# A change to a kernel

A Trainium2 kernel in raw Bass. Each change is traced through the code before it is run; then its result is given, and at the end why.

## The inputs

From the reference program:

~~~python
D_MODEL = 1024
BATCH = 1
SEQ = 1024
DEPTH = 2
DEC_BATCH = 8
DEC_SEQ = 4
PAST_LEN = 8192
PAGE_SIZE = 128
N_MIXERS = 2
BRANCH = D_MODEL
HEAD_DIM = 128
N_HEADS = BRANCH // HEAD_DIM
HEAD_DK = HEAD_DIM
HEAD_DV = HEAD_DIM
CONV_W = 3
HGRN_CHUNK = 64
N_CONV_LAYERS = (DEPTH + 1) // 2
N_HGRN_LAYERS = DEPTH // 2
RMS_EPS = 1e-6
LOG_F_FLOOR = -20.0
kernel_name = "hybrid_shortconv_hgrn2_decode_step"
_drawn_inputs = setup_inputs
def setup_inputs(seed: int = 0) -> dict:
    key = jax.random.key(seed)
    ks = jax.random.split(key, 11)
    E = BRANCH
    return {
        "x_prompt": jax.random.normal(ks[0], (BATCH, SEQ, D_MODEL), jnp.float32),
        "x_sample": jax.random.normal(ks[1], (DEC_BATCH, DEC_SEQ, D_MODEL), jnp.float32),
        "state_conv": jax.random.normal(ks[2], (N_CONV_LAYERS, DEC_BATCH, CONV_W - 1, E), jnp.float32),
        "state_hgrn": 0.5 * jax.random.normal(ks[3], (N_HGRN_LAYERS, DEC_BATCH, N_HEADS, HEAD_DK, HEAD_DV), jnp.float32),
        "norm_pre": 1.0 + 0.05 * jax.random.normal(ks[4], (DEPTH, D_MODEL), jnp.float32),
        "w_in": jax.random.normal(ks[5], (DEPTH, D_MODEL, 4 * E), jnp.float32) * D_MODEL ** -0.5,
        "conv_w": jax.random.normal(ks[6], (N_CONV_LAYERS, CONV_W, E), jnp.float32) * CONV_W ** -0.5,
        "hgrn_lb_logits": 0.5 * jax.random.normal(ks[7], (N_HGRN_LAYERS, E), jnp.float32),
        "hgrn_onorm": 1.0 + 0.05 * jax.random.normal(ks[8], (N_HGRN_LAYERS, HEAD_DV), jnp.float32),
        "w_out": jax.random.normal(ks[9], (DEPTH, E, D_MODEL), jnp.float32) * E ** -0.5,
        "norm_post": 1.0 + 0.05 * jax.random.normal(ks[10], (DEPTH, D_MODEL), jnp.float32),
    }
def setup_inputs(seed=0):
    import zlib
    import numpy as np
    out = dict(_drawn_inputs(seed))
    spreads = {}
    factors = {}
    for name, (base, spread) in spreads.items():
        noise = np.random.default_rng([zlib.crc32(name.encode()), seed]).standard_normal(out[name].shape)
        drawn = base * np.exp(spread * noise) if base else spread * noise
        out[name] = __import__('jax').numpy.asarray(drawn.astype(out[name].dtype))
    for name, factor in factors.items():
        out[name] = (out[name] * factor).astype(out[name].dtype)
    return out
~~~

## The kernel

This version passes the check below. Parts that the changes do not touch are left out, as marked.

~~~python
from contextlib import ExitStack
import concourse.bass as bass
from concourse import mybir
F32 = mybir.dt.float32
F32R = mybir.dt.float32r
U8 = mybir.dt.uint8
ALU = mybir.AluOpType
ACT = mybir.ActivationFunctionType
AX = mybir.AxisListType
P = 128
HP = P // 2
D = 1024
KT = D // P
NP = 1024
NB, NS = 8, 4
NSAMP = NB * NS
T = NP + NSAMP
CH = T // 3
# ... lines 19 to 27 left out
MASKED = (8, 16)
TT = CK + 1
# ... lines 30 to 32 left out
HT, QT = T // 2, T // 4
NQ = 4
KH = KT // 2
# ... lines 36 to 40 left out
class Events:
    def __init__(self, sem, names, last=None):
        self.sem, self.names = sem, list(names)
        self.index = {n: k for k, n in enumerate(self.names)}
        self.last = {n: k for k, n in enumerate(last)} if last else self.index
        self.cursor = 0
    def now(self, name):
        round_, k = divmod(self.cursor, len(self.names))
        index = self.last if round_ >= WRITTEN - 1 else self.index
        assert index[name] == k, (name, k)
        self.cursor += 1
        return self.sem
    def many(self, *names):
        for n in names:
            self.now(n)
        return self.sem, len(names)
    def at(self, round_, name):
        index = self.last if isinstance(round_, int) and round_ == KT - 1 else self.index
        return round_ * len(self.names) + index[name] + 1
def build(nc, x_prompt, x_sample, state_conv, state_hgrn, norm_pre, w_in, conv_w, lb_logits, onorm,
          w_out, norm_post, y_prompt, y_sample, conv_p, conv_s, hgrn_p, hgrn_s):
    ctx = ExitStack()
    with ctx:
        def sb(name, shape, dt=F32):
            return ctx.enter_context(nc.sbuf_tensor(name, shape, dt))
        def sem(name):
            return ctx.enter_context(nc.semaphore(name))
        REG = 2 * KT * T
        SLOT = 2 * KH * HT
        reg_a = sb("reg_a", [P, REG], F32R)
        reg_b_at = nc.sbuf_base
        reg_b = sb("reg_b", [P, REG], F32R)
        ARENA = 11800
        arena_at = nc.sbuf_base
        arena = sb("arena", [P, ARENA])
# ... lines 76 to 84 left out
        B_OP = {"m1": operand(reg_a, 0), "m2": operand(reg_a, 1), "m6": operand(reg_a, 2), "m7": operand(reg_a, 3),
                "m5": operand(reg_b, 0), "m4": operand(reg_b, 1), "m3": operand(reg_b, 2)}
        o_raw = nc.alloc_sbuf_tensor_at("o_raw", [P, KT * T], F32, offset=reg_b_at + 4 * 3 * SLOT)
        h_raw = o_raw[:, :].rearrange("p (k t) -> p k t", k=KT)
        def wout_tile(reg, m):
            if m < 2:
                return [wsplit[:, m, i].rearrange("p k c -> p (k c)") for i in range(2)]
            at = 2 * (m - 2) * D
            return [reg[:, at + i * D:at + (i + 1) * D] for i in range(2)]
        ident = sb("ident", [P, P])
        cst = sb("cst", [P, 65])
        PRE, POST, CW, LBL, ONRM = 0, 2 * KT, 4 * KT, 7 * KT, 8 * KT
# ... lines 97 to 101 left out
        bmask = sb("bmask", [P, NB])
        small = sb("small", [P, 48])
        class Plan:
            def __init__(self, at=0):
                self.at = at
            def take(self, n):
                self.at += n
                assert self.at <= ARENA, self.at
                return arena[:, self.at - n:self.at]
        pl = Plan(SLOT)
        c_st = pl.take(KT * 2 * NB)
        c_last = pl.take(KT * 18)
# ... lines 114 to 121 stand in the diff
        pl = Plan(WORK)
        UL = 2 + NP
        c_u = pl.take(UL + NB * (NS + 2))
        c_acc = pl.take(T)
        c_m1 = pl.take(HT)
        c_gate = pl.take(T)
        c_w = pl.take(3)
        c_s3 = pl.take(KH * P)
        RING = 3 * 2 * KH * P
        ring_at = ARENA - RING
        pl.take(ring_at - pl.at)
        ring = pl.take(RING)
        LAST_P = 2 * KT
        last_s, last_p = ring[:, 0:P], ring[0:LAST_P, P:2 * P]
        w_ring = nc.alloc_sbuf_tensor_at("w_ring", [P, RING], F32R, offset=arena_at + 4 * ring_at)
        def w_block(name):
            i = PRODUCTS.index(name)
            n = 2 * KH * P
# ... lines 140 to 143 left out
            v = v.rearrange("p (s k c) -> p s k c", s=2, k=KH)
            return [v[:, s] for s in range(2)]
        A11, A12, A21, A22 = wraw[:, 1, 0:KH], wraw[:, 1, KH:], wraw[:, 0, 0:KH], wraw[:, 0, KH:]
        S3 = c_s3.rearrange("p (k c) -> p k c", k=KH)
        A_RAW = {"m1": A11, "m2": A12, "m6": A11, "m7": S3, "m5": A21, "m4": A22, "m3": A12}
        pl = Plan()
# ... lines 150 to 174 left out
        def rows_at(at):
            return arena[:, at:at + D]
        o_x = [rows_at(i * D) for i in range(3)]
        o_n = [rows_at((3 + i) * D) for i in range(2)]
        o_t = rows_at(5 * D + 224 + T)
        o_g = rows_at(8 * T + 64)
        o_tr = [rows_at(8 * T + 64 + (1 + i) * D) for i in range(2)]
        assert 8 * T + 64 + 3 * D <= ARENA
        def raw_tile(ap):
            return ap.rearrange("p (k c) -> p k c", k=KT)
        out1_top = nc.alloc_sbuf_tensor_at("w_out1_raw", [P, 4 * D], F32, offset=reg_b_at + 4 * 3 * SLOT)
        OUT1_RAW = (wraw[:, 0], wraw[:, 1], *[raw_tile(out1_top[:, i * D:(i + 1) * D]) for i in range(4)],
                    raw_tile(rows_at(5 * D)), raw_tile(rows_at(5 * D + 224 + T + D)))
        TOP_A = 12 * D
        out2_top = nc.alloc_sbuf_tensor_at("w_out2_raw", [P, 4 * D + 2 * QD], F32, offset=reg_b_at - 4 * REG + 4 * TOP_A)
        OUT2_AGAIN = (*[raw_tile(out2_top[:, i * D:(i + 1) * D]) for i in range(4)], *[raw_tile(r) for r in o_tr],
                      wraw[:, 0], wraw[:, 1])
        smp_o = sb("smp_o", [P, KT * NSAMP])
        smp_x = (arena[:, 6 * D:6 * D + QD], out2_top[:, 4 * D:4 * D + QD])
        smp_g = (o_tr[1][:, 0:QD], out2_top[:, 4 * D + QD:])
        smp_h = o_tr[1][:, QD:2 * QD]
        smp_t, smp_n = r_tt[:, 0:QD], r_tt[:, QD:2 * QD]
        same_row = r_os
        def o_part(i, half):
            rows = (wraw[:, 0].rearrange("p k c -> p (k c)"), wraw[:, 1].rearrange("p k c -> p (k c)"), r_q, r_vr)[i]
# ... lines 200 to 207 stand in the diff
        proj_done = sem("proj_done")
        bank_free = [sem(f"bank_free{i}") for i in range(4)]
        pool_ev = Events(sem("pool_ev"), ["id0", "id"] + [f"m{m}{s}" for m in MASKED for s in "abc"]
# ... lines 211 to 220 stand in the diff
        eps_set = sem("eps_set")
        K_PE, K_DVE, K_ACT = sem("const_pe"), sem("const_dve"), sem("const_act")
        F_ACT = Events(sem("first_act"), [f"g{q}" for q in range(NQ)])
        F_DVE = Events(sem("first_dve"), ["st", "cw", "a0", "a1", "a2", "last", "o"])
        W_HI = Events(sem("block_hi"), PRODUCTS)
        W_LO = Events(sem("block_lo"), ["s3", "s1", "m1", "m2", "s2", "s4", "m6", "m7", "m5", "m4", "m3"])
        M_PE = Events(sem("block_product"), [f"{m}{q}" for m in PRODUCTS for q in range(2)])
        C_ACT = Events(sem("conv_act"), [f"{s}{side}{q}" for side in "ab" for s in ("m1", "u2", "m7") for q in range(2)]
                       + ["g1", "g0"])
        PAIR = [f"c{x}{{}}{q}" for x in ("11", "22", "21") for q in range(2)]
        C_DVE = Events(sem("conv_dve"), [n.format("a") for n in PAIR] + ["u0", "u10", "u11", "st", "cw", "a0", "a1", "a2", "last"]
                       + [n.format("b") for n in PAIR[0:2]] + ["acc0"] + [n.format("b") for n in PAIR[2:]])
        O_DVE = Events(sem("conv_out_dve"), ["acc10", "acc11", "oz", "o"])
# ... lines 234 to 236 left out
        A_PO = Events(sem("out_act"), ["s0", "s1", "sd1", "sq", "sd2"])
        V_PO = Events(sem("out_dve"), ["t0", "ms", "t1", "rs", "x1", "rs2", "xn"])
        P_TR = Events(sem("turn_pe"), ["ta", "tb"])
        V_TR = Events(sem("turn_dve"), ["ga", "gb", "lo"])
        A_TR = Events(sem("turn_act"), ["hi"])
        A_P2 = Events(sem("out2_act"), ["s0", "s1", "sd1"])
        V_P2 = Events(sem("out2_dve"), ["t0", "ms", "t1", "rs", "x"])
        first_half_x = sem("first_half_x")
        Q_PE = [Events(sem("sample_pe"), ["y", "n1", "n2", "tr"]), Events(sem("sample2_pe"), ["y", "n1"])]
        Q_ACT = [Events(sem("sample_act"), ["sq", "sd", "sq2", "sd2", "hi"]), Events(sem("sample2_act"), ["sq", "sd"])]
        Q_DVE = [Events(sem("sample_dve"), ["t", "rs", "x", "rs2", "xn", "g", "lo"]),
                 Events(sem("sample2_dve"), ["t", "rs", "x"])]
# ... lines 249 to 253 left out
        V_Y = Events(sem("out2_sum"), ["y0", "y1"])
        q_sig, z_sig = sem("q_sig"), sem("z_sig")
        PR = Events(sem("rec_pe"), ["vt", "kst", "dg", "L8", "os", "us", "L16", "L64", "L32", "kt", "u", "o0", "o1"],
# ... lines 257 to 259 left out
        VR = Events(sem("rec_dve"), GATED + ["u2", "w4", "u4", "qb", "k3c", "kl", "as", "w8", "u8", "w16", "u16", "am", "w32", "c8",
# ... lines 261 to 263 left out
        AR = Events(sem("rec_act"), ["gc", "vh", "vt", "sv", "kts", "qr", "kr", "os", "sqs", "q32", "k32", "kt", "sq0", "sq1", "sd"],
# ... lines 265 to 267 left out
        E_ACT = Events(sem("last_head_act"), ["fa", "k", "qc"])
# ... lines 269 to 291 left out
        OUT_RAW = (wraw[:, 0], wraw[:, 1], *[r[:, 0:D].rearrange("p (k c) -> p k c", k=KT) for r in (r_q, r_vr, r_f)],
                   wraw[:, 0], wraw[:, 1], r_q[:, 0:D].rearrange("p (k c) -> p k c", k=KT))
# ... lines 294 to 300 left out
        def store_sample(engine, q):
            cols, own = quarter(q)
            engine.dma_start(y_sample.rearrange("b s d -> (b s) d")[:, cols], smp_x[1][own, :]).then_inc(smp_out, 16)
        VALUE_BANK = 3
        FIRST = ((0, 0), (0, 1), (1, 0), (1, 1), (0, 2), (1, 2), (2, 0), (2, 1), (2, 2))
        block = ctx.enter_context(nc.Block())
        @block.sync
        def _(sp):
            def load_w(n, src, slot, half, guard=True):
                if guard:
                    sp.wait_ge(w_lo, n - 1)
                sp.dma_start(wraw[:, slot], src).then_inc(w_in_s[slot], 16)
# ... lines 313 to 333 stand in the diff
            def load_pair(n, side, first=False):
                p = 2 * n + side
                for slot, t in ((0, 1 + 2 * side), (1, 2 * side)):
                    src = wsrc(w_in[0], n * P + (P + COL0[t]))
                    if first:
                        sp.wait_ge(w_lo, 3 + slot)
                    else:
                        sp.wait_ge(W_LO.sem, W_LO.at(p - 1, ("m4", "m3")[slot]))
# ... lines 342 to 352 left out
            def load_x(i):
                if i >= 3:
                    sp.wait_ge(V_PO.sem, V_PO.at(i - 3, "xn"))
# ... lines 356 to 359 left out
            for k in range(KT):
                if k < 2:
                    sp.wait_ge(W_LO.sem, W_LO.at(LASTP, ("m4", "m3")[k]))
# ... lines 363 to 368 left out
            for q in range(4):
                cols, own = quarter(q)
                sp.dma_start(smp_x[0][own, :], sample_x_rows(x_sample)[:, cols]).then_inc(smp_x_in[0], 16)
                sp.dma_start(smp_g[0][own, :], norm_post[0:1, cols].broadcast_to([NSAMP, QD])).then_inc(smp_g_in[0], 16)
# ... lines 373 to 377 left out
            sp.dma_start(o_g, norm_post[0:1, :].broadcast_to([P, D])).then_inc(g_in, 16)
            QC, FC, VC, ZC = 0, D, 2 * D, 3 * D
            for i in range(CK):
                if i == 0:
# ... lines 382 to 387 left out
                    for q in range(4):
                        cols, own = quarter(q)
                        sp.dma_start(x1_dram[NP:T, cols], smp_x[0][own, :]).then_inc(smp_kept, 16)
# ... lines 391 to 418 left out
            for q in range(4):
                cols, own = quarter(q)
# ... lines 421 to 464 left out
        def _(pool):
            pool.memset(ident[:, :], 0.0).then_inc(pool_ev.now("id0"), 1)
            pool.wait_ge(pool_ev.sem, pool_ev.at(0, "id0"))
            pool.affine_select(out=ident[:, :], in_=ident[:, :], compare_op=ALU.not_equal, fill=1.0, base=0,
                               pattern=[[-1, P]], channel_multiplier=1).then_inc(pool_ev.now("id"), 1)
            for i, m in enumerate(MASKED):
# ... lines 471 to 473 left out
                pool.memset(scr, 1.0).then_inc(pool_ev.now(f"m{m}a"), 1)
                pool.wait_ge(pool_ev.sem, pool_ev.at(0, f"m{m}a"))
                pool.affine_select(out=v, in_=v, compare_op=ALU.is_ge, fill=0.0, base=0,
                                   pattern=[[-2 * m, nb], [0, m]], channel_multiplier=1).then_inc(pool_ev.now(f"m{m}b"), 1)
                pool.wait_ge(pool_ev.sem, pool_ev.at(0, f"m{m}b"))
                pool.affine_select(out=v, in_=v, compare_op=ALU.is_ge, fill=0.0, base=m - 1,
                                   pattern=[[2 * m, nb], [0, m]], channel_multiplier=-1).then_inc(pool_ev.now(f"m{m}c"), 1)
            for g in range(3):
                own = bmask[g * NSAMP:(g + 1) * NSAMP, :]
                pool.memset(own, 1.0).then_inc(pool_ev.now(f"b{g}a"), 1)
                pool.wait_ge(pool_ev.sem, pool_ev.at(0, f"b{g}a"))
                pool.affine_select(out=own, in_=own, compare_op=ALU.is_ge, fill=0.0, base=0,
                                   pattern=[[-NS, NB]], channel_multiplier=1).then_inc(pool_ev.now(f"b{g}b"), 1)
                pool.wait_ge(pool_ev.sem, pool_ev.at(0, f"b{g}b"))
                pool.affine_select(out=own, in_=own, compare_op=ALU.is_ge, fill=0.0, base=NS - 1,
                                   pattern=[[NS, NB]], channel_multiplier=-1).then_inc(pool_ev.now(f"b{g}c"), 1)
            pool.wait_ge(pool_ev.sem, pool_ev.at(0, "b2c"))
            for scr, n, blk, ev in ((st_m8, P, B8, "d"), (st_m4[0:NSAMP, :], NSAMP, B4, "e")):
                pool.memset(scr, 1.0).then_inc(pool_ev.now(ev + "0"), 1)
                pool.wait_ge(pool_ev.sem, pool_ev.at(0, ev + "0"))
                v = scr.rearrange("p (b r) -> p b r", r=blk)
                pool.affine_select(out=v, in_=v, compare_op=ALU.is_ge, fill=0.0, base=0,
                                   pattern=[[-blk, n // blk], [0, blk]], channel_multiplier=1).then_inc(pool_ev.now(ev + "1"), 1)
                pool.wait_ge(pool_ev.sem, pool_ev.at(0, ev + "1"))
                pool.affine_select(out=v, in_=v, compare_op=ALU.is_ge, fill=0.0, base=0,
                                   pattern=[[blk, n // blk], [1, blk]], channel_multiplier=-1).then_inc(pool_ev.now(ev + "2"), 1)
            pool.memset(r_qb[:, :], 0.0).then_inc(pool_ev.now("qb0"), 1)
            pool.memset(r_as[:, :], 0.0).then_inc(pool_ev.now("as0"), 1)
# ... lines 502 to 504 left out
                    pool.wait_ge(ot_done, h)
                ones = arena[:, 0:2 * T].rearrange("p (g b n) -> p g b n", g=2, n=B8)[:, :, :, B4 - 1]
                pool.memset(ones, 1.0).then_inc(pool_one, 1)
                pool.wait_ge(VR.sem, VR.at(h, "kq"))
                pool.memset(r_am, 0.0).then_inc(am_zero, 1)
            for h in range(KT):
                set_places(h)
# ... lines 512 to 527 stand in the diff
                pe.wait_ge(S_DN.sem, S_DN.at(i, "xn"))
                if i >= 2:
                    pe.wait_ge(S_DT.sem, S_DT.at(i - 2, "tb"))
# ... lines 531 to 538 stand in the diff
                for k in range(KT):
                    rhs = [s[:, k, c * CH:(c + 1) * CH] for s in src]
                    for i, (wi, hi) in enumerate(((0, 0), (1, 0), (0, 1))):
                        mm = nc.tensor.matmul(bank[b][:, 0:CH], w[wi][:, k, :], rhs[hi],
                                              start=(k == 0 and i == 0), stop=(k == KT - 1 and i == 2))
                mm.then_inc(proj_done, 1)
            def slot(i):
                return [wsplit[:, i, 0], wsplit[:, i, 1]]
            def first_group(g):
# ... lines 548 to 575 stand in the diff
                w = w_block(name)
                for q in range(2):
                    guards(q)
                    for k in range(KH):
                        for i, (wi, hi) in enumerate(((0, 0), (1, 0), (0, 1))):
                            mm = nc.tensor.matmul(bank[banks[q]][:, 0:QT], w[wi][:, k, :],
                                                  B_OP[name][hi][:, k, q * QT:(q + 1) * QT],
                                                  start=(start and k == 0 and i == 0),
                                                  stop=(k == KH - 1 and i == 2), skip_group_check=not start)
                    mm.then_inc(M_PE.now(f"{name}{q}"), 1)
            def pair_products(j, side, first=False):
# ... lines 587 to 589 left out
                def x_free(q):
# ... lines 591 to 595 left out
                    elif side == 0:
                        if q:
                            pe.wait_ge(bank_free[3], emptied(NQ))
                    else:
                        pe.wait_ge(bank_free[q], emptied(NQ))
                def y_free(q):
# ... lines 602 to 605 left out
                    else:
                        pe.wait_ge(bank_free[2], emptied(NQ))
# ... lines 608 to 616 left out
                block_product(p, "m6", X, False, lambda q: pe.wait_ge(C_ACT.sem, C_ACT.at(j - 1, f"m1{s}{q}")))
# ... lines 618 to 623 left out
                block_product(p, "m4", Z_BANKS, False, lambda q: pe.wait_ge(C_ACT.sem, C_ACT.at(j - 1, f"m7{s}{q}")))
                block_product(p, "m3", X, False, lambda q: pe.wait_ge(C_DVE.sem, C_DVE.at(j - 1, f"c22{s}{q}")))
# ... lines 626 to 632 left out
            nc.tensor.transpose(bank[6][:, 0:P], c_last[:, LAST_P:], ident[:, :]).then_inc(tail_pe, 1)
            nc.tensor.transpose(bank[7][0:LAST_P, 0:P], c_last[:, 0:LAST_P], ident[:, :]).then_inc(tail_pe, 1)
            o0 = planes(reg_a)
            def sample_products(layer, b, raws):
                for k in range(KT):
                    for q in range(4):
                        cols, own = quarter(q)
# ... lines 640 to 656 left out
            def turn_rows(i):
                r = rows_of(i)
                pe.wait_ge(V_PO.sem, V_PO.at(i, "xn"))
# ... lines 660 to 663 left out
                for half, name in enumerate(("ta", "tb")):
                    for k in range(4):
                        kk = half * 4 + k
# ... lines 667 to 700 left out
            pe.wait_ge(Q_DVE[0].sem, Q_DVE[0].at(0, "xn"))
# ... lines 702 to 719 left out
            def level(h, m, b, keys_of=r_K, queries_of=r_Q, packed=None):
                b = bank[b]
                if m >= 32:
                    for c in range(CK):
                        rows, cols = slice(c % 2 * HP, (c % 2 + 1) * HP), slice(c * HP, (c + 1) * HP)
# ... lines 725 to 728 left out
                        dst = cols if packed is None else slice(packed + c // 2 * HP, packed + (c // 2 + 1) * HP)
# ... lines 730 to 773 left out
            def rec(h, s, last, final=False):
# ... lines 775 to 828 left out
                elif s == 10:
                    pe.wait_ge(VR.sem, VR.at(h, f"s{CK - 1}"))
                    for c in range(CK):
                        dst = bank[3 + c // 4][:, tokens(c % 4)]
# ... lines 833 to 844 left out
                    pe.wait_ge(V_TR.sem, V_TR.at((2, 5, 7)[c], "lo"))
                    if c == NCH - 1:
                        pe.wait_ge(Q_DVE[0].sem, Q_DVE[0].at(0, "lo"))
# ... lines 848 to 937 left out
            for n, i in enumerate(ORDER2):
# ... lines 939 to 952 left out
                if n == 0:
                    pe.wait_ge(o_lo, KT)
                    pe.wait_ge(w_lo, NW3 + KT)
# ... lines 956 to 959 left out
            sample_norm(1, 2 * (SAMPLE2 % 4) + 1, 0, "n1", "sq")
        @block.scalar
        def _(act):
            A = nc.scalar.activation
            def split_hi(s, half, used, dst=None):
                act.wait_ge(w_in_s[s], (half + LOADED2) * 16)
                act.wait_ge(proj_done, used)
# ... lines 967 to 976 stand in the diff
                  scale=1.0 / D).then_inc(S_AN.now("sd"), 1)
            def first_hi(t):
                act.wait_ge(w_in_s[t % 2], 16 * (t // 2 + 1))
                if t >= 2:
# ... lines 981 to 991 stand in the diff
                b = (0, 2)[q % 2]
                a, e = q * QT, min((q + 1) * QT, NP)
                ins = A(c_u[:, 2 + a:2 + e], bank[b][:, 0:e - a], ACT.Copy)
                if q == NQ - 1:
                    ins = A(us[:, :, 2:], bank[b][:, e - a:QT].rearrange("p (b s) -> p b s", b=NB), ACT.Copy)
# ... lines 997 to 1018 stand in the diff
            def sums_hi(name, event, dst):
                act.wait_ge(T_DVE.sem, T_DVE.at(0, event))
                kk, tt = {"t1": (0, 0), "t3": (0, 1), "t2": (1, 1), "t4": (1, 0)}[event]
                if event == "t4":
                    act.wait_ge(proj_done, 4 * NQ)
                A(B_OP[dst][0], h_raw[:, kk * KH:(kk + 1) * KH, tt * HT:(tt + 1) * HT],
                  ACT.Copy).then_inc(T_ACT.now(name), 1)
            def block_hi(p, name, first=False):
                if name == "m1":
                    act.wait_ge(w_in_s[1], 16 * p + 48)
                elif name == "m4":
                    act.wait_ge(w_in_s[0], 16 * p + 48)
                elif name in ("m6", "m7", "m5", "m3"):
                    act.wait_ge(W_LO.sem, W_LO.at(p, {"m6": "s2", "m7": "s3", "m5": "s1", "m3": "s4"}[name]))
                if not first:
                    act.wait_ge(M_PE.sem, M_PE.at(p - 1, f"{name}1"))
                elif name in ("m1", "m2"):
                    act.wait_ge(proj_done, 3 * NQ)
                elif name in ("m6", "m7"):
                    act.wait_ge(proj_done, 4 * NQ)
                A(w_block(name)[0], A_RAW[name], ACT.Copy).then_inc(W_HI.now(name), 1)
            first_hi(2)
            sums_hi("h5", "t1", "m5")
            sums_hi("h7", "t3", "m7")
            first_hi(3)
# ... lines 1044 to 1046 left out
            for q in range(NQ):
                act.wait_ge(proj_done, 3 * NQ + q + 1)
                A(c_gate[:, q * QT:(q + 1) * QT], bank[J0_BANK[q]][:, 0:QT], ACT.Sigmoid).then_inc(F_ACT.now(f"g{q}"), 1)
            for name in PRODUCTS[2:]:
                block_hi(0, name, True)
            def move(j, what, s, banks, product, dst, guard):
                p = 2 * j - 2 + "ab".index(s)
                for q in range(2):
# ... lines 1055 to 1057 left out
                    A(dst[:, q * QT:(q + 1) * QT], bank[banks[q]][:, 0:QT], ACT.Copy).then_inc(C_ACT.now(f"{what}{s}{q}"), 1)
# ... lines 1059 to 1162 left out
                    act.wait_ge(P_TR.sem, P_TR.at(i - 2, "tb"))
# ... lines 1164 to 1172 left out
            def evac(kind, c, done, h, b=None):
                act.wait_ge(proj_done, done)
                src = bank[c if b is None else b][:, 0:CH]
                cols = slice(c * CH, (c + 1) * CH)
# ... lines 1177 to 1236 left out
            def move32(h):
                act.wait_ge(PR.sem, PR.at(h, "L32"))
                for odd in range(2):
                    for two in range(2):
                        at, first = odd * HP + two * 32, two * HP
                        dst = r_am[first:first + 32, :].rearrange("p (c two t) -> p c two t", two=2, t=P)
# ... lines 1243 to 1245 left out
            def move_wide(h):
                act.wait_ge(PR.sem, PR.at(h, "L32"))
                act.wait_ge(VR.sem, VR.at(h, "c16"))
                for odd in range(2):
                    for two in range(2):
                        at, first = odd * HP + two * 32, two * HP
                        dst = r_am[first:first + 32, :].rearrange("p (c two t) -> p c two t", two=2, t=P)
                        src = bank[4][at:at + 32, 0:256].rearrange("p (c t) -> p c t", t=HP)
                        A(dst[:, :, odd, first + 32:first + 64], src[:, :, two * 32:two * 32 + 32], ACT.Copy)
                for odd in range(2):
                    dst = r_am[0:HP, :].rearrange("p (c two t) -> p c two t", two=2, t=P)
# ... lines 1257 to 1278 left out
                        act.wait_ge(V_TR.sem, V_TR.at(CK - 1, "lo"))
# ... lines 1280 to 1337 left out
                    act.wait_ge(V_TR.sem, V_TR.at(CK - 1, "lo"))
# ... lines 1339 to 1358 left out
            def split_out(k):
                act.wait_ge(*OUT_LANDED[k])
                act.wait_ge(proj_done, G_OUT2 if k else G_OUT2 - 3)
                A(wout_tile(reg_a, k)[0].rearrange("p (k c) -> p k c", k=KT), OUT_RAW[k], ACT.Copy).then_inc(w_hi, 1)
            act.wait_ge(VR.sem, VR.at(KT - 1, "lb"))
            for c in range(NCH):
                act.wait_ge(bank_free[c], emptied(bank_use(NW2) + 3 + 4 * (KT - 1)))
# ... lines 1366 to 1368 left out
            A(r_Q, r_q, ACT.Copy).then_inc(E_ACT.now("qc"), 1)
# ... lines 1370 to 1385 left out
            act.wait_ge(w_lo, NW3 + KT)
# ... lines 1387 to 1416 left out
                store_sample(act, q)
        @block.vector
        def _(dve):
            V = nc.vector
            def split_lo(count, s, dst=None, hi=None):
                dve.wait_ge(w_hi, count)
                d, h = (wsplit[:, s, 1], wsplit[:, s, 0]) if dst is None else (dst, hi)
# ... lines 1424 to 1451 stand in the diff
                dve.wait_ge(proj_done, 2 * q + 2)
                dve.wait_ge(bank_free[2 * q % 4], emptied(2 * q // 4 + 1))
                b = J0_BANK[(2 * q + 1) % 4]
                a, e = q * QT, min((q + 1) * QT, NP)
                ins = V.tensor_tensor(c_u[:, 2 + a:2 + e], c_u[:, 2 + a:2 + e], bank[b][:, 0:e - a], ALU.mult)
                if q == NQ - 1:
                    ins = V.tensor_tensor(us[:, :, 2:], us[:, :, 2:], bank[b][:, e - a:QT].rearrange("p (b s) -> p b s", b=NB),
                                          ALU.mult)
                ins.then_inc(bank_free[(2 * q + 1) % 4], 1)
            def first_lo(t):
# ... lines 1462 to 1492 stand in the diff
                V.tensor_copy(masks[m][:, :], st_ms[:, 64 * i:64 * i + 64])
            V.tensor_copy(mask8[:, :], st_m8)
            V.tensor_copy(mask4[:, :], st_m4[0:NSAMP, :])
            V.memset(c_u[:, 0:2], 0.0)
            def taps(j, ev, round_):
                V.tensor_copy(us[:, :, 0:2], c_st[:, bass.ds(j * 2 * NB, 2 * NB)]
                              .rearrange("p (b w) -> p b w", b=NB)).then_inc(ev.now("st"), 1)
                for w in range(3):
                    ins = V.tensor_copy(c_w[:, w:w + 1], cst[:, bass.ds(j + CW + w * KT, 1)])
# ... lines 1502 to 1504 left out
                V.tensor_scalar(accs, us[:, :, 0:NS], c_w[:, 0:1], None, ALU.mult).then_inc(ev.now("a0"), 1)
                for w in (1, 2):
# ... lines 1507 to 1509 left out
                    V.scalar_tensor_tensor(accs, us[:, :, w:w + NS], c_w[:, w:w + 1], accs, ALU.mult,
                                           ALU.add).then_inc(ev.now(f"a{w}"), 1)
                V.tensor_copy(c_last[:, bass.ds(j * 2, 2)], c_u[:, NP:NP + 2])
                V.tensor_copy(c_last[:, bass.ds(j * 16 + LAST_P, 16)].rearrange("p (b w) -> p b w", b=NB),
                              us[:, :, NS:]).then_inc(ev.now("last"), 1)
            B11, B12 = h_raw[:, 0:KH, 0:HT], h_raw[:, 0:KH, HT:]
            B21, B22 = h_raw[:, KH:, 0:HT], h_raw[:, KH:, HT:]
            def sums_lo(name, hi_name, src, dst):
                dve.wait_ge(T_ACT.sem, T_ACT.at(0, hi_name))
                V.tensor_tensor(B_OP[dst][1], src, B_OP[dst][0].bitcast(F32), ALU.subtract).then_inc(T_DVE.now(name), 1)
            def block_sums(p, *names):
                for name in names:
# ... lines 1522 to 1528 left out
                    elif name == "s2":
                        dve.wait_ge(W_LO.sem, W_LO.at(p, "m2"))
# ... lines 1531 to 1535 left out
            def block_lo(p, *names):
                for name in names:
                    dve.wait_ge(W_HI.sem, W_HI.at(p, name))
                    hi, lo = w_block(name)
                    V.tensor_tensor(lo, A_RAW[name], hi.bitcast(F32), ALU.subtract).then_inc(W_LO.now(name), 1)
# ... lines 1541 to 1543 left out
            V.tensor_tensor(B11, B12, B11, ALU.subtract).then_inc(T_DVE.now("t1"), 1)
            dve.wait_ge(T_DVE.sem, T_DVE.at(0, "t1"))
            V.tensor_tensor(B12, B22, B12, ALU.subtract).then_inc(T_DVE.now("t3"), 1)
            for c in (1, 3):
                dve.wait_ge(bank_free[c], emptied(2))
# ... lines 1549 to 1551 left out
            for q in range(NQ):
                dve.wait_ge(proj_done, 2 * NQ + q + 1)
                cols = slice(q * QT, (q + 1) * QT)
                V.tensor_tensor(c_acc[:, cols], bank[J0_BANK[q]][:, 0:QT], c_acc[:, cols], ALU.mult).then_inc(bank_free[q], 1)
            dve.wait_ge(T_DVE.sem, T_DVE.at(0, "t3"))
            V.tensor_tensor(B22, B22, B11, ALU.subtract).then_inc(T_DVE.now("t2"), 1)
            def first_gate(q):
                dve.wait_ge(F_ACT.sem, F_ACT.at(0, f"g{q}"))
                cols = slice(q * QT, (q + 1) * QT)
# ... lines 1561 to 1579 left out
            def combine(j, what, s, moved, product, banks, dst, src):
                p = 2 * j - 2 + "ab".index(s)
                for q in range(2):
                    dve.wait_ge(C_ACT.sem, C_ACT.at(j - 1, f"{moved}{s}{q}"))
                    dve.wait_ge(M_PE.sem, M_PE.at(p, f"{product}{q}"))
                    cols = slice(q * QT, (q + 1) * QT)
                    V.tensor_tensor(dst[:, cols], src[:, cols], bank[banks[q]][:, 0:QT],
                                    ALU.add).then_inc(C_DVE.now(f"{what}{s}{q}"), 1)
            def conv_o_lo(k):
                dve.wait_ge(oc_hi, k + 1)
                hi, lo = planes(reg_a)
                V.tensor_tensor(lo[:, k, 0:NP], o_raw[:, k * T:k * T + NP], hi[:, k, 0:NP].bitcast(F32),
                                ALU.subtract).then_inc(oc_lo, 1)
            def out_lo(k):
                hi, lo = [w.rearrange("p (k c) -> p k c", k=KT) for w in wout_tile(reg_b, k)]
                dve.wait_ge(w_hi, NW1 + k + 1)
                V.tensor_tensor(lo, OUT1_RAW[k], hi.bitcast(F32), ALU.subtract).then_inc(w_lo, 1)
            def last_half(j):
                for q in range(2):
                    dve.wait_ge(M_PE.sem, M_PE.at(2 * j - 1, f"m3{q}"))
                    cols = slice(HT + q * QT, HT + (q + 1) * QT)
# ... lines 1601 to 1699 left out
                    V.tensor_scalar(smp_n, smp_x[0], small[:, 46:47], None, ALU.mult).then_inc(ev.now("xn"), 1)
# ... lines 1701 to 1708 left out
                    dve.wait_ge(Q_ACT[0].sem, Q_ACT[0].at(0, "hi"))
# ... lines 1710 to 1729 left out
            def turned(i):
                r = rows_of(i)
                dst = o_tr[i % 2].rearrange("p (k t) -> p k t", k=KT)
                if i >= 2:
                    dve.wait_ge(A_TR.sem, A_TR.at(i - 2, "hi"))
                    dve.wait_ge(V_TR.sem, V_TR.at(i - 2, "lo"))
# ... lines 1736 to 1744 left out
                dve.wait_ge(A_TR.sem, A_TR.at(i, "hi"))
# ... lines 1746 to 1780 left out
            def pairs(ap, m):
# ... lines 1782 to 1805 left out
            def masked(m, b):
                dst = r_am.rearrange("p (c b two r) -> p c b two r", c=CK, two=2, r=m)[:, :, :, 1, :]
# ... lines 1808 to 1897 left out
            def out2_lo(k):
                hi, lo = [w.rearrange("p (k c) -> p k c", k=KT) for w in wout_tile(reg_a, k)]
                dve.wait_ge(w_hi, NW3 + k + 1)
                V.tensor_tensor(lo, OUT_RAW[k], hi.bitcast(F32), ALU.subtract).then_inc(w_lo, 1)
            def rec(h, s, last, final=False):
# ... lines 1903 to 1975 left out
                elif s == 7 and final:
# ... lines 1977 to 1983 left out
                    dst = r_am[0:HP, :].rearrange("p (c two t) -> p c two t", two=2, t=P)[:, :, :, HP:]
# ... lines 1985 to 1992 left out
                elif s == 9:
                    dve.wait_ge(PR.sem, PR.at(h, "u"))
                    dve.wait_ge(s0_out, h * 16 + 16)
                    for c in range(CK):
                        cols = slice(c * P, (c + 1) * P)
# ... lines 1998 to 2020 left out
            def evac(kind, c, j):
                sig, buf = (q_sig, r_q) if kind == "q" else (z_sig, r_g)
                cols = slice(c * CH, (c + 1) * CH)
# ... lines 2024 to 2090 left out
~~~

## The check

Each version is built for the chip and then run in the instruction-level simulator with its race detector on. The run must end, and the outputs must be finite and agree with the reference within bounds. A version can fail by a data race, a semaphore race, a deadlock, NaN or inf, wrong values, a read of memory that it has not written, or a refusal by the build. The simulator fills memory that was never written with NaN and refuses most reads of bytes that still belong to an earlier tile.

## Change 1, to the kernel above

~~~diff
--- before.py
+++ after.py
@@ -114,8 +114,10 @@
         WORK = pl.at
         st_row = pl.take(D)
         st_vec = pl.take(P)
-        st_x = [pl.take(D) for _ in range(3)]
-        st_n = [pl.take(D) for _ in range(2)]
+        first_x = nc.alloc_sbuf_tensor_at("first_x", [P, KT * D], F32, offset=reg_b_at - 4 * REG + 4 * 2 * SLOT)
+        st_x = [*[first_x[:, i * D:(i + 1) * D] for i in range(KT)], pl.take(D)]
+        st_d = [pl.take(P) for _ in range(2)]
+        SCALED = 4
         st_lb = pl.take(4 * KT).rearrange("p (a k) -> p a k", a=4)
         st_ms = pl.take(len(MASKED) * 64)
         st_m8, st_m4 = pl.take(P), pl.take(NSAMP)
@@ -200,8 +202,8 @@
             return rows[:, half * HALF:(half + 1) * HALF]
         bank = [ctx.enter_context(nc.psum_tensor(f"bank{i}", [P, 512], F32)) for i in range(8)]
         x1_dram = nc.dram_tensor("x1_scratch", (T, D), F32, kind="Internal").ap()
-        x_in = [sem(f"x_in{i}") for i in range(3)]
-        vec_in, cst_in = sem("vec_in"), sem("cst_in")
+        x_in = [sem(f"x_in{i}") for i in range(TT)]
+        pre_in, vec_in, cst_in = sem("norm_pre_in"), sem("vec_in"), sem("cst_in")
         w_in_s = [sem(f"w_loaded{i}") for i in range(2)]
         w_hi, w_lo = sem("w_hi"), sem("w_lo")
         out_in_q, out_in_v, out_in_f = sem("w_out_in_q"), sem("w_out_in_v"), sem("w_out_in_f")
@@ -211,10 +213,10 @@
                          + [f"b{g}{s}" for g in range(3) for s in "abc"]
                          + ["d0", "d1", "d2", "e0", "e1", "e2", "qb0", "as0"])
         S_AN = Events(sem("start_act_norm"), ["sq", "sd"])
-        S_AT = Events(sem("start_act_split"), ["hi"])
+        S_AT = Events(sem("start_act_split"), ["hi0", "hi1"])
         S_DN = Events(sem("start_dve_norm"), ["rs", "xn"])
         S_DT = Events(sem("start_dve_split"), ["ta", "tb"])
-        S_LO = Events(sem("start_dve_lo"), ["lo"])
+        S_LO = Events(sem("start_dve_lo"), ["lo0", "lo1"])
         T_DVE = Events(sem("sums_dve"), ["t1", "t3", "t2", "l7", "l6", "l5", "t4", "l4"])
         T_ACT = Events(sem("sums_act"), ["h5", "h7", "h6", "h4"])
         S_PE = Events(sem("start_pe"), ["ta", "tb"])
@@ -313,21 +315,21 @@
             def load_input(i):
                 r = rows_of(i)
                 src = x_prompt[0, i * P:(i + 1) * P, :] if i < 8 else x_sample.rearrange("b s d -> (b s) d")
-                sp.dma_start(st_x[i % 3][0:r, :], src).then_inc(x_in[i % 3], 16)
-            load_input(0)
-            for src, row, n in ((norm_pre, PRE, 2), (norm_post, POST, 2), (conv_w[0], CW, 3), (lb_logits, LBL, 1)):
-                sp.dma_start(st_vec[row:row + n * KT, :], src.rearrange("l (k p) -> (l k) p", p=P)).then_inc(vec_in, 16)
-            sp.dma_start(st_vec[ONRM:ONRM + 1, :], onorm).then_inc(vec_in, 16)
-            sp.dma_start(st_row[0:2 * NB, :], state_conv[0].rearrange("b w c -> (b w) c")).then_inc(cst_in, 16)
-            for i in range(9):
-                if i >= 3:
-                    sp.wait_ge(S_DN.sem, S_DN.at(i - 3, "xn"))
-                if i:
-                    load_input(i)
-                if i == 3:
+                sp.dma_start(st_x[i][0:r, :], src).then_inc(x_in[i], 16)
+            def load_vector(src, row, n, done):
+                sp.dma_start(st_vec[row:row + n * KT, :], src.rearrange("l (k p) -> (l k) p", p=P)).then_inc(done, 16)
+            for i in range(TT):
+                load_input(i)
+                if i == 0:
+                    load_vector(norm_pre, PRE, 2, pre_in)
+                if i == 2:
                     load_w(0, wsrc(w_in[0], 0), 0, 0, False)
                 if i == 4:
                     load_w(1, wsrc(w_in[0], 2 * D), 1, 0, False)
+            for src, row, n in ((norm_post, POST, 2), (conv_w[0], CW, 3), (lb_logits, LBL, 1)):
+                load_vector(src, row, n, vec_in)
+            sp.dma_start(st_vec[ONRM:ONRM + 1, :], onorm).then_inc(vec_in, 16)
+            sp.dma_start(st_row[0:2 * NB, :], state_conv[0].rearrange("b w c -> (b w) c")).then_inc(cst_in, 16)
             COL0 = (0, 2 * D, D, 3 * D)
             for t in (2, 3):
                 load_w(t, wsrc(w_in[0], COL0[t]), t % 2, 1)
@@ -512,16 +514,17 @@
         @block.tensor
         def _(pe):
             pe.wait_ge(pool_ev.sem, pool_ev.at(0, "id"))
-            pe.wait_ge(vec_in, 5 * 16)
-            nc.tensor.transpose(bank[7][:, 0:65], st_vec[0:65, :], ident[0:65, 0:65]).then_inc(K_PE, 1)
-            pe.wait_ge(cst_in, 16)
-            for k in range(KT):
-                mm = nc.tensor.transpose(bank[6][:, k * 16:(k + 1) * 16], st_row[0:16, k * P:(k + 1) * P],
-                                         ident[0:16, 0:16])
-                if k < NQ:
-                    mm.then_inc(bank_free[k], 1)
-            mm.then_inc(K_PE, 1)
-            pe.wait_ge(K_DVE, 2)
+            pe.wait_ge(pre_in, 16)
+            nc.tensor.transpose(bank[7][:, 0:2 * KT], st_vec[0:2 * KT, :], ident[0:2 * KT, 0:2 * KT]).then_inc(K_PE, 1)
+            def turn_constants():
+                pe.wait_ge(vec_in, 4 * 16)
+                pe.wait_ge(cst_in, 16)
+                pe.wait_ge(S_DT.sem, S_DT.at(7, "tb"))
+                nc.tensor.transpose(bank[6][:, 0:65], st_vec[0:65, :], ident[0:65, 0:65])
+                for k in range(KT):
+                    mm = nc.tensor.transpose(bank[6][:, P + k * 16:P + (k + 1) * 16], st_row[0:16, k * P:(k + 1) * P],
+                                             ident[0:16, 0:16])
+                mm.then_inc(K_PE, 1)
             pairs = ((3, 4), (5, 6))
             def turn_input(i):
                 r = rows_of(i)
@@ -531,8 +534,13 @@
                 for half in range(2):
                     for k in range(4):
                         kk = half * 4 + k
-                        mm = nc.tensor.transpose(bank[pairs[i % 2][half]][:, k * P:k * P + r],
-                                                 st_n[i % 2][0:r, kk * P:(kk + 1) * P], ident[0:r, 0:r])
+                        dst, src = bank[pairs[i % 2][half]][:, k * P:k * P + r], st_x[i][0:r, kk * P:(kk + 1) * P]
+                        if i < SCALED:
+                            mm = nc.tensor.matmul(dst, src, st_d[i % 2][:, :], start=True, stop=True)
+                        else:
+                            mm = nc.tensor.transpose(dst, src, ident[0:r, 0:r])
+                        if i == 0 and k < 2:
+                            mm.then_inc(bank_free[2 * half + k], 1)
                     mm.then_inc(S_PE.now("ta" if half == 0 else "tb"), 1)
             def group(b, w, src, c, use):
                 pe.wait_ge(bank_free[c], emptied(use))
@@ -548,28 +556,31 @@
                 t, q = (g % 2, g // 2) if g < 2 * NQ else (g // NQ, g % NQ)
                 b = J0_BANK[g % 4]
                 pe.wait_ge(bank_free[g % 4], emptied(g // 4))
-                pe.wait_ge(w_lo, t + 1)
-                pe.wait_ge(S_LO.sem, S_LO.at(q, "lo"))
+                pe.wait_ge(w_hi, t + 1)
                 w = slot(t % 2)
                 cols = slice(q % 2 * QT, (q % 2 + 1) * QT)
-                for k in range(KT):
-                    src = B_OP[(("m1", "m4"), ("m2", "m3"))[k // KH][q // 2]]
-                    for i, (wi, hi) in enumerate(((0, 0), (1, 0), (0, 1))):
+                for i, (wi, hi) in enumerate(((0, 0), (1, 0), (0, 1))):
+                    for k in range(KT):
+                        if i == 0 and k % KH == 0:
+                            pe.wait_ge(S_AT.sem, S_AT.at(q, f"hi{k // KH}"))
+                        elif i == 1 and k == 0:
+                            pe.wait_ge(w_lo, t + 1)
+                        elif i == 2 and k % KH == 0:
+                            pe.wait_ge(S_LO.sem, S_LO.at(q, f"lo{k // KH}"))
+                        src = B_OP[(("m1", "m4"), ("m2", "m3"))[k // KH][q // 2]]
                         mm = nc.tensor.matmul(bank[b][:, 0:QT], w[wi][:, k, :], src[hi][:, k % KH, cols],
                                               start=(k == 0 and i == 0), stop=(k == KT - 1 and i == 2))
                 mm.then_inc(proj_done, 1)
-            def keep_busy(n):
-                for k in range(n):
-                    nc.tensor.transpose(bank[0][:, 0:P], ident[:, :], ident[:, :])
-            BETWEEN = {2: 12, 3: 8, 4: 8}
-            START = {4: 0, 5: 1, 6: 2, 7: 3, 8: 4}
+            START = {3: (0,), 4: (1,), 6: (2, 3), 7: (4,)}
             for i in range(TT):
                 turn_input(i)
-                if i in BETWEEN:
-                    keep_busy(BETWEEN[i])
-                if i in START:
-                    first_group(START[i])
+                for g in START.get(i, ()):
+                    if g == 3:
+                        pe.wait_ge(K_DVE, 1)
+                    first_group(g)
             for g in range(5, 4 * NQ):
+                if g == 6:
+                    turn_constants()
                 first_group(g)
             def block_product(p, name, banks, start, guards):
                 pe.wait_ge(W_LO.sem, W_LO.at(p, name))
@@ -967,10 +978,10 @@
                 A(wsplit[:, s, 0] if dst is None else dst, wraw[:, s], ACT.Copy).then_inc(w_hi, 1)
             def normalise(i):
                 r = P if i < 8 else NSAMP
-                act.wait_ge(x_in[i % 3], 16 * (i // 3 + 1))
+                act.wait_ge(x_in[i], 16)
                 if i:
                     act.wait_ge(S_AN.sem, S_AN.at(i - 1, "sq"))
-                A(reg_b[0:r, 0:D], st_x[i % 3][0:r, :], ACT.Square,
+                A(reg_b[0:r, 0:D], st_x[i][0:r, :], ACT.Square,
                   accum_out=small[0:r, i:i + 1]).then_inc(S_AN.now("sq"), 1)
                 act.wait_ge(S_AN.sem, S_AN.at(i, "sq"))
                 A(small[0:r, 16 + i:17 + i], small[0:r, i:i + 1], ACT.Sqrt, bias=eps[0:r, :],
@@ -981,11 +992,10 @@
                     act.wait_ge(proj_done, 2 * NQ - 1 + t % 2)
                 A(wsplit[:, t % 2, 0], wraw[:, t % 2], ACT.Copy).then_inc(w_hi, 1)
             def token_hi(q):
-                act.wait_ge(S_DT.sem, S_DT.at((2, 4, 6, 8)[q], "tb"))
                 for kk in range(2):
-                    ins = A(B_OP[(("m1", "m4"), ("m2", "m3"))[kk][q // 2]][0][:, :, q % 2 * QT:(q % 2 + 1) * QT],
-                            h_raw[:, kk * KH:(kk + 1) * KH, q * QT:(q + 1) * QT], ACT.Copy)
-                ins.then_inc(S_AT.now("hi"), 1)
+                    act.wait_ge(S_DT.sem, S_DT.at((2, 4, 6, 8)[q], ("ta", "tb")[kk]))
+                    A(B_OP[(("m1", "m4"), ("m2", "m3"))[kk][q // 2]][0][:, :, q % 2 * QT:(q % 2 + 1) * QT],
+                      h_raw[:, kk * KH:(kk + 1) * KH, q * QT:(q + 1) * QT], ACT.Copy).then_inc(S_AT.now(f"hi{kk}"), 1)
             us = c_u[:, UL:].rearrange("p (b s) -> p b s", b=NB)
             def first_v(q):
                 act.wait_ge(proj_done, 2 * q + 1)
@@ -997,22 +1007,23 @@
                 ins.then_inc(bank_free[b], 1)
             act.wait_ge(eps_set, 1)
             A(small[:, 47:48], eps[:, :], ACT.Sqrt)
-            normalise(0)
-            normalise(1)
-            for i in range(9):
-                if i + 2 < TT:
-                    normalise(i + 2)
-                if i == 1:
-                    first_hi(0)
-                if i == 3:
-                    first_hi(1)
-                if i in (2, 4, 6, 8):
-                    token_hi(i // 2 - 1)
-                if i == 6:
-                    first_v(0)
-                if i == 8:
-                    first_v(1)
-            act.wait_ge(K_DVE, 3)
+            for i in range(3):
+                normalise(i)
+            first_hi(0)
+            normalise(3)
+            normalise(4)
+            token_hi(0)
+            first_hi(1)
+            normalise(5)
+            normalise(6)
+            first_v(0)
+            token_hi(1)
+            normalise(7)
+            normalise(8)
+            token_hi(2)
+            first_v(1)
+            token_hi(3)
+            act.wait_ge(K_DVE, 4)
             A(st_lb[:, 1], st_lb[:, 0], ACT.Exp).then_inc(K_ACT, 1)
             first_v(2)
             first_v(3)
@@ -1424,28 +1435,33 @@
                 V.tensor_tensor(d, wraw[:, s], h.bitcast(F32), ALU.subtract).then_inc(w_lo, 1)
             V.memset(eps[:, :], EPS).then_inc(eps_set, 1)
             dve.wait_ge(K_PE, 1)
-            V.tensor_copy(cst[:, :], bank[7][:, 0:65]).then_inc(K_DVE, 1)
-            dve.wait_ge(K_PE, 2)
-            V.tensor_copy(c_st, bank[6][:, 0:KT * 16]).then_inc(K_DVE, 1)
-            dve.wait_ge(K_DVE, 2)
-            V.tensor_tensor(st_lb[:, 0], cst[:, LBL:LBL + KT], cst[:, LBL:LBL + KT], ALU.subtract).then_inc(K_DVE, 1)
+            V.tensor_copy(cst[:, 0:2 * KT], bank[7][:, 0:2 * KT]).then_inc(K_DVE, 1)
+            def constants():
+                dve.wait_ge(K_PE, 2)
+                V.tensor_copy(cst[:, 2 * KT:], bank[6][:, 2 * KT:65]).then_inc(K_DVE, 1)
+                V.tensor_copy(c_st, bank[6][:, P:P + KT * 16]).then_inc(K_DVE, 1)
+                dve.wait_ge(K_DVE, 2)
+                V.tensor_tensor(st_lb[:, 0], cst[:, LBL:LBL + KT], cst[:, LBL:LBL + KT], ALU.subtract).then_inc(K_DVE, 1)
             def normalise(i):
                 r = P if i < 8 else NSAMP
                 dve.wait_ge(S_AN.sem, S_AN.at(i, "sd"))
                 V.reciprocal(small[0:r, 32 + i:33 + i], small[0:r, 16 + i:17 + i]).then_inc(S_DN.now("rs"), 1)
                 dve.wait_ge(S_DN.sem, S_DN.at(i, "rs"))
-                if i >= 2:
-                    dve.wait_ge(S_PE.sem, S_PE.at(i - 2, "tb"))
-                V.tensor_scalar(st_n[i % 2][0:r, :], st_x[i % 3][0:r, :], small[0:r, 32 + i:33 + i], None,
-                                ALU.mult).then_inc(S_DN.now("xn"), 1)
+                if i < SCALED:
+                    if i >= 2:
+                        dve.wait_ge(S_PE.sem, S_PE.at(i - 2, "tb"))
+                    V.tensor_scalar(st_d[i % 2][:, :], ident[:, :], small[:, 32 + i:33 + i], None,
+                                    ALU.mult).then_inc(S_DN.now("xn"), 1)
+                else:
+                    V.tensor_scalar(st_x[i][0:r, :], st_x[i][0:r, :], small[0:r, 32 + i:33 + i], None,
+                                    ALU.mult).then_inc(S_DN.now("xn"), 1)
             def token_lo(q):
-                dve.wait_ge(S_AT.sem, S_AT.at(q, "hi"))
                 cols = slice(q % 2 * QT, (q % 2 + 1) * QT)
                 for kk in range(2):
+                    dve.wait_ge(S_AT.sem, S_AT.at(q, f"hi{kk}"))
                     op = B_OP[(("m1", "m4"), ("m2", "m3"))[kk][q // 2]]
-                    ins = V.tensor_tensor(op[1][:, :, cols], h_raw[:, kk * KH:(kk + 1) * KH, q * QT:(q + 1) * QT],
-                                          op[0][:, :, cols].bitcast(F32), ALU.subtract)
-                ins.then_inc(S_LO.now("lo"), 1)
+                    V.tensor_tensor(op[1][:, :, cols], h_raw[:, kk * KH:(kk + 1) * KH, q * QT:(q + 1) * QT],
+                                    op[0][:, :, cols].bitcast(F32), ALU.subtract).then_inc(S_LO.now(f"lo{kk}"), 1)
             us = c_u[:, UL:].rearrange("p (b s) -> p b s", b=NB)
             accs = c_acc[:, NP:].rearrange("p (b s) -> p b s", b=NB)
             def first_u(q):
@@ -1462,31 +1478,49 @@
                 dve.wait_ge(w_hi, t + 1)
                 V.tensor_tensor(wsplit[:, t % 2, 1], wraw[:, t % 2], wsplit[:, t % 2, 0].bitcast(F32),
                                 ALU.subtract).then_inc(w_lo, 1)
-            normalise(0)
-            for i in range(9):
+            def scale_turned(i):
                 r = P if i < 8 else NSAMP
-                if i < 8:
-                    normalise(i + 1)
                 for half, name in enumerate(("ta", "tb")):
                     dve.wait_ge(S_PE.sem, S_PE.at(i, name))
                     src = bank[((3, 4), (5, 6))[i % 2][half]][:, :].rearrange("p (k t) -> p k t", k=4)[:, :, 0:r]
                     g = cst[:, PRE + 4 * half:PRE + 4 * half + 4].unsqueeze(2).broadcast_to([P, 4, r])
                     V.tensor_tensor(h_raw[:, 4 * half:4 * half + 4, i * P:i * P + r], src, g, ALU.mult).then_inc(S_DT.now(name), 1)
-                if i in (2, 4):
-                    first_lo(i // 2 - 1)
-                if i in (3, 5, 7):
-                    token_lo(i // 2 - 1)
-                if i == 8:
-                    first_u(0)
+            dve.wait_ge(pool_ev.sem, pool_ev.at(0, "id"))
+            normalise(0)
+            normalise(1)
+            dve.wait_ge(K_DVE, 1)
+            scale_turned(0)
+            normalise(2)
+            scale_turned(1)
+            first_lo(0)
+            normalise(3)
+            scale_turned(2)
+            normalise(4)
+            token_lo(0)
+            first_lo(1)
+            normalise(5)
+            scale_turned(3)
+            scale_turned(4)
+            normalise(6)
+            token_lo(1)
+            scale_turned(5)
+            scale_turned(6)
+            normalise(7)
+            normalise(8)
+            first_u(0)
+            token_lo(2)
+            scale_turned(7)
+            scale_turned(8)
+            first_u(1)
             token_lo(3)
-            first_u(1)
+            constants()
             dve.wait_ge(K_ACT, 1)
             V.reciprocal(st_lb[:, 2], st_lb[:, 1]).then_inc(K_DVE, 1)
-            dve.wait_ge(K_DVE, 4)
+            dve.wait_ge(K_DVE, 5)
             V.tensor_tensor(st_lb[:, 3], st_lb[:, 1], st_lb[:, 2], ALU.mult).then_inc(K_DVE, 1)
-            dve.wait_ge(K_DVE, 5)
+            dve.wait_ge(K_DVE, 6)
             V.tensor_tensor(lb[:, 0], st_lb[:, 3], st_lb[:, 3], ALU.subtract).then_inc(K_DVE, 1)
-            dve.wait_ge(K_DVE, 6)
+            dve.wait_ge(K_DVE, 7)
             V.tensor_scalar(lb[:, 1], lb[:, 0], -1.0, 1.0, ALU.mult, ALU.add).then_inc(K_DVE, 1)
             dve.wait_ge(pool_ev.sem, pool_ev.at(0, "as0"))
             for i, m in enumerate(MASKED):
~~~

### Trace

1. The hunks in order.
 - Arena plan: `st_x` moves to `first_x` over reg_a, except its ninth entry. `st_n` goes and `st_d` (2 x P) comes. The later `st_*` offsets shift down.
 - Semaphores: `x_in` grows to TT entries, `pre_in` is new, and `S_AT`/`S_LO` get two events per round.
 - SP: no wait between input loads. `norm_pre` is loaded early; the other vectors and `st_row` are loaded last.
 - PE: the first constant transpose covers 16 rows. The rest moves to `turn_constants()` at g == 6, in bank 6. `bank_free` is primed from `turn_input(0)`. Tiles 0 to 3 use matmul with a diagonal. `first_group` loops by part, then by k.
 - ACT: `normalise`, `token_hi` and the order change, and the `K_DVE` wait becomes 4.
 - DVE: `constants()`, diagonal scaling, half-wise `token_lo`, a new order, and `K_DVE` counts raised by one.

2. Does `first_x` fit and stay clear? SLOT = 2*4*528 = 4224, and reg_a holds 16896 floats. `first_x` takes 8448 to 16640, which is slots 2 and 3 (m6, m7). The start phase writes m1 and m2 (reg_a slots 0, 1) and m4 and m3 (reg_b slots 1, 2). The Square dump goes to reg_b[0:1024], slot 0. The printed `h7` write to m7 waits for `t3`. DVE issues that after `scale_turned(8)`, which waited for `S_PE` of all nine tiles. This closes.

3. Is the diagonal matmul right? For i < 4, r = 128. lhsT is `st_x[i][0:128, kk*128...]` and rhs is `st_d`. The result is x.T @ diag(rs), the scaled transpose, FP32 on both sides. Each has start=True, and nothing accumulates in those banks, so clearing the bits does no harm. `st_d[i % 2]` is rewritten only after `S_PE.at(i - 2, "tb")`. DVE waits for `id` before reading `ident`. For i >= 4 scaling is in place, and PE waits for `xn`. ACT's Square read of the same tile precedes `sd`, which DVE waits for. This closes.

4. Are the bank counts intact? `2 * half + k` with k < 2 gives 0, 1, 2, 3, one increment each, as before. k = 3 carries the `S_PE` increment, so no instruction carries both. Group 3 adds a wait on `K_DVE` 1, after the bank 7 copy. That fits a J0_BANK entry of 7, though its definition is left out.

5. Does bank 6 collide? `turn_constants` waits for `S_DT.at(7, "tb")`. Tile 7 is odd, so its second half was the last use of bank 6, and tile 8 uses banks 3 and 4. Columns 0 to 64 and 128 to 255 are disjoint. DVE reads after `K_PE` 2. The bank is clear.

6. Do the `K_DVE` numbers hold? Norm_pre copy gives 1, the rest of cst 2, `c_st` 3, the subtract 4, the reciprocal 5, the product 6, lb[0] 7, lb[1] 8. The subtract waits for 2, which covers LBL columns 56 to 63. ACT waits for 4 before Exp, and later waits are 5, 6 and 7. All match. Any consumer in left-out lines cannot be checked.

7. Does the new order stall? Group 0 needs `hi0`, `hi1`, `lo0`, `lo1` of round 0. ACT issues these after normalise(4); DVE after `scale_turned(2)` and normalise(4). Group 0 comes after turn_input(3), which needs `xn` 3, earlier on DVE. turn_input(4) follows group 0 and needs only `xn` 4, issued before `token_lo(0)`. At the end, `constants()` waits for `K_PE` 2, after group 5. Group 5 needs bank uses freed by `first_v(1)` and `first_u(1)` at most, both ahead of `constants()`. No cycle appears.

8. Who owns the bytes of `st_row` now that it is used late? WORK = 4224 + 128 + 144 = 4496. `st_row = pl.take(D)` takes arena 4496 to 5520 and `st_vec` takes 5520 to 5648. Then `pl = Plan(WORK)` restarts, and `c_u = pl.take(UL + NB * (NS + 2))` takes 1026 + 48 = 1074 floats, 4496 to 5570. So `c_u` starts exactly on `st_row` and ends 50 floats into `st_vec`.

9. What kept the two apart before? The old PE stream ran `pe.wait_ge(cst_in, 16)`, transposed `st_row`, and waited for `K_DVE` 2 before turning any input. Every projection, and so every `c_u` write, came after the last read of `st_row`. The diff removes that wait and both transposes from the head of the PE stream.

10. What orders them now? SP issues `sp.dma_start(st_row[0:2 * NB, :], ...)` after all nine inputs, with increment `cst_in`. The only printed waiter in this phase is `pe.wait_ge(cst_in, 16)` in `turn_constants`, before group 6. ACT runs `first_v(0)` earlier: `act.wait_ge(proj_done, 1)`, then `A(c_u[:, 2 + a:2 + e], ...)` with a = 0, e = 264. That writes arena 4498 to 4762 on all 128 partitions, including partitions 0 to 15 that hold `st_row` columns 2 to 265.

11. Could `proj_done` 1 imply `cst_in`? Group 0 waits for `bank_free`, `w_hi`, `S_AT`, `w_lo` and `S_LO`. These lead back to `x_in[i]`, `w_in_s[0]`, `pre_in` and `pool_ev`. None is `cst_in`. Being issued on the same SP queue gives no order here: the loads that group 0 waits for are issued before the `st_row` load, and the Trainium skill's DMA page says completion is not FIFO per issuing engine and that only the full semaphore count means the data landed. Besides, ACT waits on nothing from that DMA. The DMA write and the ACT write to the same SBUF bytes are unordered on every schedule.

12. Even if the DMA lands first, what is transposed? By g == 6, `first_v(0)` has written `c_u` 2 to 265, and `first_v(1)` (proj_done 3) and `first_u(0)` also fall in that range or the next 264 columns. `turn_constants` then reads `st_row[0:16, 0:128]` and its neighbours holding projection values in place of `state_conv`. `c_st` would be wrong and the sample convolution with it. This fault would show only in the values, after the race.

13. Among the other overlaps, `st_x[8]` at 5648 to 6672 lies mostly under `c_acc`, `st_ms` at 6960 to 7088 under `c_m1`, and `st_m4` at 7216 to 7248 under `c_gate`. Their last readers are DVE's copies or PE's transpose of tile 8. The printed `c_gate` write waits for `proj_done` 13 or more, and banks for those groups are freed by DVE after the mask copies. They add nothing stronger.

14. Ranking: the unordered writes to arena 4498 to 4762, partitions 0 to 15, hold on every schedule and are met at the first `first_v(0)`. Wrong `c_st` values follow only later. The forecast is a data race between the `st_row` DMA and ACT's write of `c_u`.

Verdict before the run: it fails with a data race (chance of passing: 4 in 100).

### Result

The version failed with a data race.

~~~text
RaceCondition: Single-core race (core 0)
WRITE(arena) without proper synchronization with prior op WRITE(arena) that updates cst_in to 16, but this WRITE only waited on cst_in >= 0. The prior op is SDMA packets on HWDGE queue of SP (qSPDynamicHW) engines 0,1,2,3,4,5,6,7,8,9,10,11,12,13,14,15 (#16 on engine 0).
Prior Instruction I-75 :  SP DMACopy out=[dt.float32@arena_set+4496:[[11800, 16], [1, 1024]]] in=[dt.float32@in_state_conv_set:[[1024, 16], [1, 1024]]] queue=qSPDynamicHW mode=Copy oob_is_err=True cce_op=AluOpType.bypass single_packet=False ant_dge_precooked=True  update:S[cst_in]+=16
Current Instruction I-4370 : ACT Activation wait:S[proj_done]>=1 out=[dt.float32@arena_set+4498:[[11800, 128], [1, 264]]] in=[dt.float32@bank0_set:[[512, 128], [1, 264]], 0, 1, 0] func=ActivationFunctionType.Copy  update:S[bank_free0]++1
~~~

## Trying a fix

Steps 8 to 11 found this fault. I-75 is the `st_row` load at arena 4496, and I-4370 is `first_v(0)` writing 264 columns from 4498 after only `proj_done` 1. A repair in the arena plan must keep `st_row` off the early `c_u` writes without moving `st_vec` onto them.

~~~diff
--- before.py
+++ after.py
@@ -113,5 +113,5 @@
         c_last = pl.take(KT * 18)
         WORK = pl.at
-        st_row = pl.take(D)
+        pl.take(D)
         st_vec = pl.take(P)
         first_x = nc.alloc_sbuf_tensor_at("first_x", [P, KT * D], F32, offset=reg_b_at - 4 * REG + 4 * 2 * SLOT)
@@ -122,4 +122,5 @@
         st_ms = pl.take(len(MASKED) * 64)
         st_m8, st_m4 = pl.take(P), pl.take(NSAMP)
+        st_row = pl.take(D)
         pl = Plan(WORK)
         UL = 2 + NP
~~~

`st_row` moves to 7248 to 8272, within ARENA; other offsets stay. There it meets `c_gate`, written from `proj_done` 13, and `c_w` and probably `c_s3`, which DVE writes after `constants()`. All follow the transposes before group 6. `st_vec` is first met by `first_v(3)` at `proj_done` 7, also later. The remaining risk is an unprinted `K_DVE` count or reader of the constants, so a pass is likely. Chance of passing: 84 in 100.

The patched version passed the check.

The pass confirms that the race is gone and that no `K_DVE` count in left-out lines stopped the run; the patched version was not run on a chip. The patch cures the fault: the early `c_u` writes no longer meet `st_row`, and no wait is added. It gives up 1024 arena floats at `WORK` in the start phase and keeps the change's order. `st_vec` needs no mending, as PE's order protects it. That DVE writes `c_s3` only after `constants()` rests on left-out lines; the run reported no race there.

## Why change 1 failed

The deciding rule comes from the code's offsets and waits: after `pl = Plan(WORK)` two buffers own the same bytes, so each write of the later one to those bytes needs a path from the load and its last read. Before the change, `pe.wait_ge(cst_in, 16)` and `pe.wait_ge(K_DVE, 2)` gave every `proj_done` that path.

A chip would be harmed (not run): either the late DMA overwrites `c_u`, or the transpose takes projection values for `state_conv`.

The trace in hindsight. The forecast before the run was right. Steps 8 to 11 decided it.

Step 7 is false in "turn_input(4) follows group 0 and needs only `xn` 4". PE also runs `pe.wait_ge(S_DT.sem, S_DT.at(i - 2, "tb"))`, here tile 2. `scale_turned(2)` precedes `token_lo(0)` on DVE, so the finding of no cycle stands.

Step 9 overstates when it says that both transposes leave the head of the PE stream: a transpose of the first 16 rows of `st_vec` stays there, as step 1 says. It does not read `st_row`, so the finding stands.

Step 4 rested on the left-out `J0_BANK`. Step 12's second fault, the stale read of `st_row`, is absent from the patched version, where `c_u` no longer covers those bytes. Step 12 is false in "This fault would show only in the values". By the printed waits, `first_v(1)` waits for `proj_done` 3 and raises `bank_free[2]`, for which PE next waits in group 6, after `turn_constants`. Its write to `st_row` columns 266 to 529 and the transposes' read of them are therefore unordered too, which is a second race.

To carry over. When a load and its consumer are moved later in a kernel whose arena plan restarts at the same offset, recompute which buffers share those bytes and check that every write of the later buffer to those bytes is still ordered after the load and its last read.
